# A change to a kernel

A Trainium2 kernel in raw Bass. Each change is traced through the code before it is run; then its result is given, and at the end why.

## The inputs

From the reference program:

~~~python
D_MODEL = 1024
BATCH = 1
SEQ = 1024
DEPTH = 1
DEC_BATCH = 8
DEC_SEQ = 4
PAST_LEN = 8192
PAGE_SIZE = 128
D_MIX = 2 * D_MODEL
D_SSM = D_MIX // 2
SSM_HEAD_DIM = 64
SSM_HEADS = D_SSM // SSM_HEAD_DIM
SSM_GROUPS = 2
HEADS_PER_GROUP = SSM_HEADS // SSM_GROUPS
SSM_STATE = 128
CONV_K = 4
C_CONV = D_SSM + 2 * SSM_GROUPS * SSM_STATE
SSD_CHUNK = 128
D_SG = D_MIX - D_SSM
SG_CHUNK = 128
SG_HEADS = 8
SG_HEAD_DIM = D_SG // SG_HEADS
IN_COLS = D_SSM + C_CONV + SSM_HEADS + 2 * D_SG
N_EXPERT_GROUPS = 4
EXPERTS_PER_GROUP = 8
N_EXPERTS = N_EXPERT_GROUPS * EXPERTS_PER_GROUP
TOP_K = 2
D_FF_EXPERT = D_MODEL // 2
MOE_BLOCK = 128
EPS = 1e-6
kernel_name = 'hymba_ssd_gmlp_hiermoe_step'
~~~

The reference program's inputs, by name, type and shape:

~~~text
x_prompt: float32 [1, 1024, 1024]
x_sample: float32 [8, 4, 1024]
state_conv: float32 [1, 8, 3, 1536]
state_ssm: float32 [1, 8, 2, 8, 64, 128]
norm_mix_w: float32 [1, 1024]
w_in: float32 [1, 1024, 4624]
conv_w: float32 [1, 4, 1536]
conv_b: float32 [1, 1536]
dt_bias: float32 [1, 16]
a_log: float32 [1, 16]
d_skip: float32 [1, 16]
ssm_norm_w: float32 [1, 1024]
sg_norm_w: float32 [1, 1024]
sg_w: float32 [1, 8, 128, 128]
sg_b: float32 [1, 8, 128]
w_out: float32 [1, 2048, 1024]
norm_ffn_w: float32 [1, 1024]
w_router_group: float32 [1, 1024, 4]
b_router_group: float32 [1, 4]
w_router_expert: float32 [1, 1024, 32]
b_router_expert: float32 [1, 32]
w_gate: float32 [1, 32, 1024, 512]
w_up: float32 [1, 32, 1024, 512]
w_down: float32 [1, 32, 512, 1024]
norm_final_w: float32 [1024]
~~~

## The kernel

This version passes the check below. Parts that the changes do not touch are left out, as marked.

~~~python
import math
from contextlib import ExitStack
import concourse.bass as bass
from concourse import mybir
ALU = mybir.AluOpType
ACT = mybir.ActivationFunctionType
AX = mybir.AxisListType
F32 = mybir.dt.float32
I32 = mybir.dt.int32
U32 = mybir.dt.uint32
F32R = mybir.dt.float32r
P = 128
D = 1024
KT = D // P
SEQ = 1024
DEC_B, DEC_S = 8, 4
TS = DEC_B * DEC_S
T = SEQ + TS
NT = SEQ // P
HEADS, HD, NSTATE, GROUPS = 16, 64, 128, 2
CONV_K = 4
C_CONV = D + 2 * GROUPS * NSTATE
SGH = 8
E, EG, EPG = 32, 4, 8
FF = D // 2
EPS = 1e-6
MAXBLK = -(-2 * T // P) + E
# ... lines 28 to 32 left out
CT_N = 12
N_TILES = 36
Q_Z, Q_V = 12, 20
def wait(eng, sem, value):
    if not (isinstance(value, int) and value <= 0):
        eng.wait_ge(sem, value)
def then_own(eng, ins, sem, value):
    ins.then_inc(sem, 1)
    eng.wait_ge(sem, value)
def rows_of(t):
    return TS if isinstance(t, int) and t == NT else P
def split_product(nc, acc, parts_l, parts_r, start, stop):
    (lh, ll), (rh, rl) = parts_l, parts_r
    nc.tensor.matmul(acc, lh, rh, start=start, stop=False)
    nc.tensor.matmul(acc, lh, rl, start=False, stop=False)
    return nc.tensor.matmul(acc, ll, rh, start=False, stop=stop)
# ... lines 49 to 53 left out
    def after(ins):
        done(ins)
        pool.wait_ge(C["const_made"], made[0])
    def select(t, pattern, base, mult, op=ALU.is_ge, fill=0.0):
        after(nc.gpsimd.affine_select(out=t, in_=t, compare_op=op, fill=fill, base=base, pattern=pattern,
                                      channel_multiplier=mult))
# ... lines 60 to 63 left out
    for name, step, mult, op in (("le", 1, -1, ALU.is_ge), ("lt", 1, -1, ALU.is_gt), ("gt", -1, 1, ALU.is_gt)):
# ... lines 65 to 88 left out
SMALL_AT = 152320
ARENA = 203904
TABLES_AT = 194560
PLACE_AT = SMALL_AT + 20480
GROUP = 3
def front(nc, A, S, C, bank):
    with ExitStack() as ctx:
        def sem(name):
            return ctx.enter_context(nc.semaphore(name))
        at = S["at"]
        used = [SMALL_AT]
        def own(name, shape, dt=F32):
            t = at(name, used[0], shape, dt)
            used[0] += -(-4 * math.prod(shape[1:]) // 32) * 32
            assert used[0] <= ARENA, (name, used[0])
            return t
# ... lines 105 to 145 left out
        tail = own("tail", [P, CT_N, DEC_B + 1, CONV_K - 1])
# ... lines 147 to 158 left out
        def late(name, shape):
            t = at(name, spare[0], shape)
            spare[0] += -(-4 * math.prod(shape[1:]) // 32) * 32
            assert spare[0] <= old_conv_at + 2464, name
            return t
# ... lines 164 to 168 left out
        run, dtk = S["run"], S["dtk"]
# ... lines 170 to 182 left out
        hn = [at("hn0", SMALL_AT, [P, D]), at("hn1", SMALL_AT + 7168, [P, D])]
        junk = at("junk", SMALL_AT + 11264, [P, D])
# ... lines 185 to 198 left out
        zeroed, consts_done = sem("zeroed"), sem("consts_done")
        out_stored = sem("front_out_stored")
# ... lines 201 to 205 left out
        yo_used, yd_used, gated, y_rms, yn_ready = (sem(n) for n in ("yo_used", "yd_used", "gated", "y_rms", "yn_ready"))
# ... lines 207 to 213 left out
        late_loaded = sem("late_loaded")
# ... lines 215 to 224 left out
        tail_stored, dve_own, act_own = sem("tail_stored"), sem("dve_own"), sem("act_own")
# ... lines 226 to 240 left out
        def rows(t):
            return slice(t * P, t * P + rows_of(t))
        block = ctx.enter_context(nc.Block())
        @block.sync
        def _(sp):
            def load_w(q):
                sp.dma_start(w[q % 2][:], A["w_in_tiles"][q]).then_inc(w_loaded[q % 2], 16)
            def load_x(t):
                src = xs if t == NT else xp[rows(t), :]
# ... lines 250 to 439 left out
        def _(pe):
# ... lines 441 to 473 left out
            def turn(q):
# ... lines 475 to 479 left out
                for g in range(3):
# ... lines 481 to 486 left out
                    for s in range(4 if g < 2 else 1):
                        t = 4 * g + s
                        r = rows_of(t)
                        dst = bank[3 + g][:, s * P:(s + 1) * P] if t < NT else bank[5][0:TS, 384:512]
                        last = nc.tensor.transpose(dst, feat[j][:, t * P:t * P + r], C["ident"][:])
# ... lines 492 to 506 left out
                last = nc.tensor.transpose(bank[6][0:r, 32 * t:32 * t + 32], dt_raw[:, rows(t)], C["ident"][0:32, 0:32])
# ... lines 508 to 514 left out
            for q in range(3, Q_V):
# ... lines 516 to 529 left out
                if q == Q_Z + 3:
                    pe.wait_ge(seg_ready, 1)
                    acc = bank[6][0:TS, :].rearrange("p (h l) -> p h l", h=HEADS)
# ... lines 533 to 564 left out
                        last = nc.tensor.transpose(banks[half][:, q * P:q * P + r], y_t[0:r, k * P:(k + 1) * P], C["ident"][0:r, 0:r])
                    last.then_inc(yT_psum, 1)
            for i in range(NT):
# ... lines 568 to 577 left out
                def sums(quarters):
                    for q in quarters:
                        if q >= 2:
                            pe.wait_ge(seg_exp, 4 * i + q)
                        acc = bank[6 + q % 2][:].rearrange("p (h l) -> p h l", h=4)
                        nc.tensor.matmul(acc, gt_r[:], seg_h[:, 4 * q:4 * q + 4, :], start=True, stop=False)
                        nc.tensor.matmul(acc, gt_r[:], seg_l[:, 4 * q:4 * q + 4, :], start=False, stop=True).then_inc(seg_psum, 1)
                def diag(hd):
# ... lines 586 to 668 left out
                        last = nc.tensor.transpose(banks[half][:, q * P:q * P + r], hn[t % 2][0:r, k * P:(k + 1) * P], C["ident"][0:r, 0:r])
# ... lines 670 to 676 left out
            def counts(g):
                pe.wait_ge(assigned, g + 1)
                acc = bank[7][:, 0:E * (GROUP + 1)].rearrange("p (t e) -> p t e", e=E)
# ... lines 680 to 743 left out
                                last = nc.tensor.transpose(bank[6 + c // 4][0:TS, (c % 4) * P:(c % 4 + 1) * P], yoT_s[:, c, :], C["ident"][:])
# ... lines 745 to 773 left out
        def _(act):
            links = [0]
            S["act_own"] = act_own, links
            def after(ins):
                links[0] += 1
                then_own(act, ins, act_own, links[0])
            def norm_stats(t):
# ... lines 781 to 784 left out
                nc.scalar.activation(stat[j][0:r, 1:2], stat[j][0:r, 0:1], ACT.Sqrt, bias=C["eps"][0:r, :],
                                     scale=1.0 / D).then_inc(rms_done, 1)
# ... lines 787 to 1018 left out
        def _(dve):
            for j in range(2):
                nc.vector.memset(raw[j][:, 0:3], 0.0).then_inc(zeroed, 1)
            links = [0]
# ... lines 1023 to 1026 left out
            def after(ins):
                linked(ins)
                dve.wait_ge(dve_own, links[0])
# ... lines 1030 to 1094 left out
            def dt_begin():
                dve.wait_ge(dt_psum, NB3 + 1)
                got = bank[6][:, 0:32 * (NT + 1)].rearrange("p (t c) -> p t c", c=32)
# ... lines 1098 to 1196 left out
            for i in range(NT):
# ... lines 1198 to 1232 left out
                for g in range(GROUPS):
# ... lines 1234 to 1237 left out
                    ins = nc.vector.tensor_tensor(y[:, s], y[:, s], z[:, s], ALU.mult)
# ... lines 1239 to 1265 left out
            def finish_sg(t):
# ... lines 1267 to 1270 left out
                for q in range(2):
                    dve.wait_ge(sv_psum, 2 * t + q + 1)
                    hs = slice(4 * q, 4 * q + 4)
                    got = bank[6 + q][:].rearrange("p (h t) -> p h t", h=4)[:, :, 0:r]
                    if r == P:
                        ins = nc.vector.tensor_tensor(ysgt[:, hs, :], got, sgb[:, hs, :], ALU.add)
                    else:
                        for hh in range(4):
                            seqs = lambda s: s.rearrange("p (b s) -> p b s", s=DEC_S)
                            ins = nc.vector.tensor_tensor(seqs(ysgt[:, 4 * q + hh, 0:TS]), seqs(got[:, hh, :]),
# ... lines 1281 to 1327 left out
            def route(g):
                t0 = GROUP * g
                tiles = slice(t0, t0 + GROUP)
# ... lines 1331 to 1366 left out
            def gates(g):
                tiles = slice(GROUP * g, GROUP * (g + 1))
# ... lines 1369 to 1377 left out
                after(nc.vector.tensor_tensor(S["gate"][:, tiles, :], top, wide(r1[:, 3, :], 2), ALU.mult))
            def count(g):
                tiles = slice(GROUP * g, GROUP * (g + 1))
                dve.wait_ge(count_psum, g + 1)
                wait(dve, counted, g)
                got = bank[7][:, 0:E * (GROUP + 1)].rearrange("p (t e) -> p t e", e=E)
                after(nc.vector.tensor_tensor(S["before"][:, tiles, :], got[:, 0:GROUP, :], run[:].unsqueeze(1).to_broadcast([P, GROUP, E]), ALU.add))
                nc.vector.tensor_tensor(run[:], got[:, GROUP, :], run[:], ALU.add).then_inc(counted, 1)
            def place(g):
                tiles = slice(GROUP * g, GROUP * (g + 1))
                if g == 0:
                    dve.wait_ge(old_stored, 16 * DEC_B)
# ... lines 1390 to 1401 left out
                dve.wait_ge(dve_own, links[0])
# ... lines 1403 to 1421 left out
            for g in range(3):
                for k in range(16):
                    if g == 0:
                        if k == 0:
                            dve.wait_ge(late_loaded, 32)
# ... lines 1427 to 1464 left out
        def _(pool):
# ... lines 1466 to 1468 left out
            def store_turned(q, dst, col):
                j = 0 if q >= Q_V else q % 2
                pool.wait_ge(tr_free, 3 * turn_of(q) + 3)
                pool.dma_start(dst[0:SEQ, col:col + P].rearrange("(t p) c -> p t c", p=P), stage[j][:, 0:NT, :]).then_inc(stage_stored[j], 16)
                pool.dma_start(dst[SEQ:T, col:col + P], stage[j][0:TS, NT, :]).then_inc(stage_stored[j], 16)
            def segs(i):
                pool.wait_ge(seg_psum, 4 * i + 1)
                for seg, part in ((seg_h, dta_h), (seg_l, dta_l)):
                    ins = nc.gpsimd.tensor_tensor(seg[:], C["le"][:].unsqueeze(1).to_broadcast([P, HEADS, P]),
# ... lines 1478 to 1484 left out
            for q in range(Q_V - 1):
# ... lines 1486 to 1493 left out
                if q == Q_Z + 1:
                    pool.wait_ge(consts_done, N_CONSTS)
                    for seg, part in ((seg_hs, dta_h), (seg_ls, dta_l)):
                        ins = nc.gpsimd.tensor_tensor(seg[:], le_s[:].unsqueeze(1).to_broadcast([TS, HEADS, TS]),
# ... lines 1498 to 1512 left out
            for i in range(NT):
# ... lines 1514 to 1523 left out
                wait(pool, gated, i)
# ... lines 1525 to 1546 left out
def experts(nc, A, S, C, bank):
    with ExitStack() as ctx:
        def sb(name, shape, dt=F32):
            return ctx.enter_context(nc.sbuf_tensor(name, shape, dt))
        def sem(name):
            return ctx.enter_context(nc.semaphore(name))
        at = S["at"]
        used = [TABLES_AT]
        def own(name, shape, dt=F32):
            t = at(name, used[0], shape, dt)
            used[0] += -(-4 * math.prod(shape[1:]) // 32) * 32
            assert used[0] <= ARENA, (name, used[0])
            return t
        N_ASG = 2 * (NT + 1)
        over = own("over", [P, E, NT + 1])
        n_blk, blk_end, row0 = own("n_blk", [P, E]), own("blk_end", [P, E]), own("row0", [P, E])
# ... lines 1563 to 1573 stand in the diff
        wgu, wd, wgu_h = (S[n] for n in ("wgu", "wd", "wgu_h"))
        wgu_l = at("wgu_l", 104448, [P, KT, 2, FF], F32R)
# ... lines 1576 to 1584 stand in the diff
        src_ready, dst_ready, xg_loaded = sem("src_ready"), sem("dst_ready"), sem("xg_loaded")
        gu_split, gu_used = sem("gu_split"), sem("gu_used")
        down_high, down_split, down_used = sem("down_high"), sem("down_split"), sem("down_used")
        x_high, h_high = sem("xb_high"), sem("h_high")
        silu_done, hid_ready = sem("silu_done"), sem("hid_ready")
# ... lines 1590 to 1596 stand in the diff
            return eng.value_load(blk_i[0:1, MAXBLK:MAXBLK + 1], min_val=MINBLK - 3, max_val=MAXBLK - 3)
        @block.sync
        def _(sp):
            def expert(i):
                e = sp.value_load(blk_i[0:1, bass.ds(i, 1)], min_val=0, max_val=E - 1)
                return bass.ds(e, 1)
            def load_gate_up(i):
                e = expert(i)
                at = [held(sp, i * 4 + (p - 3)) for p in range(4)]
                for p in range(4):
                    wait(sp, gu_split, at[p])
                    sp.dma_start(wgu[:, 2 * p:2 * p + 2].rearrange("p k n f -> p (k n f)"), A["w_gate_up"][e, p].rearrange("e p f -> p (e f)")).then_inc(gate_up_loaded[p], 16)
            def load_down(i):
                e = expert(i)
                at = [held(sp, i * 4 + (p - 3)) for p in range(4)]
# ... lines 1612 to 1636 stand in the diff
                                    bounds_check=T - 1, oob_is_err=False).then_inc(xg_loaded, 16)
            m = blocks_but_three(pool)
            def gather(i):
                wait(pool, xg_loaded, i * 16)
                then_own(pool, nc.gpsimd.tensor_copy(src[:], of_row[:, 0, bass.ds(i, 1)]), src_ready, i)
                wait(pool, xT_psum, i * 2)
                pool.sem_inc(holder, 1)
                pool.indirect_dma_start(out=xg[:], out_offset=None, in_=S["hn"],
# ... lines 1645 to 1669 stand in the diff
                pe.wait_ge(xg_loaded, i * 16 + 16)
                wait(pe, xT_done, i)
                for half in range(2):
                    for q in range(4):
                        last = nc.tensor.transpose(bank[4 + half][:, q * P:(q + 1) * P], xg[:, (4 * half + q) * P:(4 * half + q + 1) * P],
                                                   C["ident"][:])
                    last.then_inc(xT_psum, 1)
            def gate_up(i):
                wait(pe, hid_ready, i)
                for k in range(KT):
                    if k % 2 == 0:
                        pe.wait_ge(gu_split, i * 4 + (k // 2 + 1))
# ... lines 1682 to 1686 left out
                    if k % 2:
                        last.then_inc(gu_used, 1)
            def turn_hid(i):
                pe.wait_ge(hid_ready, i + 1)
                for f in range(FF // P):
                    last = nc.tensor.transpose(bank[6][:, f * P:(f + 1) * P], hid[:, f * P:(f + 1) * P], C["ident"][:])
                last.then_inc(hT_psum, 1)
            def down(i, first=2, turn_hid_at=None):
                pe.wait_ge(hT_done, i + 1)
                parts = (hT_h, hT_l) if first == 2 else (last_h, last_l)
                wait(pe, y_done, i if first == 2 else 0)
                for f in range(FF // P):
                    if f == turn_hid_at:
                        turn_hid(i + 1)
                    pe.wait_ge(down_split, i * 4 + (f + 1))
# ... lines 1702 to 1704 left out
                                             start=(f == 0), stop=(f == FF // P - 1))
                    last.then_inc(down_used, 1)
            for a in range(N_ASG):
                if a % (2 * GROUP) == 0 and a < 4 * GROUP + 1:
                    pe.wait_ge(placed, 1 if a < 4 * GROUP else 2)
                r = P if a < 2 * NT else TS
# ... lines 1711 to 1717 stand in the diff
            gate_up(0)
            turn_x(1)
            turn_hid(0)
            with pe.Fori(1, m + 1) as i:
                gate_up(i)
                turn_x(i + 1)
                down(i - 1)
                turn_hid(i)
# ... lines 1726 to 1731 stand in the diff
                for p in pieces:
                    act.wait_ge(gate_up_loaded[p], i * 16 + 16)
                    wait(act, gu_used, i * 4 + (p - 3))
                    s = slice(2 * p, 2 * p + 2)
                    nc.scalar.copy(wgu_h[:, s], wgu[:, s]).then_inc(gu_high, 1)
            def high_down(i, pieces=range(4)):
                for p in pieces:
                    act.wait_ge(down_loaded[p], i * 16 + 16)
                    wait(act, down_used, i * 4 + (p - 3))
                    nc.scalar.copy(wd_h[:, p, :], wd[:, p, :]).then_inc(down_high, 1)
            def high_x(i):
                act.wait_ge(xT_psum, i * 2 + 2)
                wait(act, gu_used, i * 4)
                nc.scalar.copy(xh[:], S["banks45"][:].rearrange("p (k t) -> p k t", k=KT)).then_inc(x_high, 1)
            def silu(i):
                act.wait_ge(gu_used, i * 4 + 4)
                wait(act, hid_ready, i)
                nc.scalar.activation(act_g[:], bank[0][:, :], ACT.Silu).then_inc(silu_done, 1)
            def high_hid(i, part=hT_h):
                act.wait_ge(hT_psum, i + 1)
                wait(act, down_used, i * 4 if part is hT_h else 0)
                nc.scalar.copy(part[:], bank[6][:].rearrange("p (k t) -> p k t", k=4)).then_inc(h_high, 1)
            high_x(0)
            m = blocks_but_three(act) + 1
            def block_of(i):
                high_gate_up(i + 1, range(3))
                silu(i)
                high_x(i + 1)
                high_gate_up(i + 1, range(3, 4))
                high_down(i)
                high_hid(i)
            block_of(0)
            with act.Fori(1, m + 1) as i:
                block_of(i)
            silu(m + 1)
# ... lines 1767 to 1772 stand in the diff
            def after(ins):
                links[0] += 1
                then_own(dve, ins, chain, links[0])
            after(nc.vector.tensor_tensor(over[:], S["run"][:].unsqueeze(2).to_broadcast([P, E, NT + 1]),
                                          C["row_step"][:].unsqueeze(1).to_broadcast([P, E, NT + 1]), ALU.is_gt))
            after(nc.vector.tensor_reduce(n_blk[:], over[:], AX.X, ALU.add))
# ... lines 1779 to 1782 left out
            def blocks_of(a0, a1):
# ... lines 1784 to 1788 left out
                nc.vector.tensor_tensor(in_block[:, a0:a1, :], C["column_no"][:, 0:WIDE].unsqueeze(1).to_broadcast([P, n, WIDE]),
                                        of_block[:, a0:a1].unsqueeze(2).to_broadcast([P, n, WIDE]), ALU.is_equal).then_inc(placed, 1)
            def place_last():
# ... lines 1792 to 1796 left out
                tiles = slice(2 * GROUP, 3 * GROUP)
# ... lines 1798 to 1810 left out
            nc.vector.tensor_scalar(blk_i[:, MAXBLK:], blk_end[0:1, E - 1:E], -3.0, None, ALU.add).then_inc(table_ready, 1)
            after(nc.vector.tensor_scalar(ended[:], blk_end[0:MAXBLK, :], C["row_no"][0:MAXBLK, :], None, ALU.is_le))
            after(nc.vector.tensor_reduce(blk_col[:], ended[:], AX.X, ALU.add))
            nc.vector.tensor_scalar(blk_col[:], blk_col[:], float(E - 1), None, ALU.min).then_inc(blk_ready, 1)
            dve.wait_ge(rows_psum, 1)
            signed = of_row_f[:, 1, :]
            after(nc.vector.tensor_copy(signed, bank[0][:, 0:MAXBLK]))
            after(nc.vector.tensor_scalar(of_row_f[:, 2, :], signed, 0.0, float(4 * T), ALU.is_equal, ALU.mult))
            after(nc.vector.scalar_tensor_tensor(out=of_row_f[:, 0, :], in0=signed, scalar=-1.0, in1=signed, op0=ALU.mult, op1=ALU.max))
            after(nc.vector.scalar_tensor_tensor(out=of_row_f[:, 0, :], in0=of_row_f[:, 0, :], scalar=-1.0, in1=of_row_f[:, 2, :],
# ... lines 1821 to 1835 stand in the diff
                for p in pieces:
                    dve.wait_ge(gu_high, i * 4 + (p + 1))
                    s = slice(2 * p, 2 * p + 2)
                    nc.vector.tensor_tensor(wgu_l[:, s], wgu[:, s], wgu_h[:, s].bitcast(F32), ALU.subtract).then_inc(gu_split, 1)
            def low_x(i):
                dve.wait_ge(x_high, i + 1)
                nc.vector.tensor_tensor(xl[:], S["banks45"][:].rearrange("p (k t) -> p k t", k=KT), xh[:].bitcast(F32), ALU.subtract).then_inc(xT_done, 1)
            def low_down(i, pieces=range(4)):
                for p in pieces:
                    dve.wait_ge(down_high, i * 4 + (p + 1))
                    nc.vector.tensor_tensor(wd_l[:, p, :], wd[:, p, :], wd_h[:, p, :].bitcast(F32), ALU.subtract).then_inc(down_split, 1)
            def low_hid(i, parts=(hT_h, hT_l)):
                dve.wait_ge(h_high, i + 1)
                nc.vector.tensor_tensor(parts[1][:], bank[6][:].rearrange("p (k t) -> p k t", k=4), parts[0][:].bitcast(F32),
                                        ALU.subtract).then_inc(hT_done, 1)
# ... lines 1851 to 1854 left out
            def block_of(i, first=False):
                low_gate_up(i + 1, range(3))
                gated(i)
                low_x(i + 1)
                low_gate_up(i + 1, range(3, 4))
                low_down(i)
                if not first:
                    unload_y(i - 1)
                low_hid(i)
# ... lines 1864 to 1991 stand in the diff
        def sb(name, shape, dt=F32):
            return ctx.enter_context(nc.sbuf_tensor(name, shape, dt))
        C = {
            "ident": sb("ident", [P, P]), "eps": sb("eps", [P, 1]), "ones": sb("ones", [P, P]), "le": sb("le", [P, P]),
            "lt": sb("lt", [P, P]), "gt": sb("gt", [P, P]), "same": sb("same", [TS, TS]),
            "repeat": sb("repeat", [DEC_S, TS]),
            "expert_no": sb("expert_no", [P, E]), "row_step": sb("row_step", [P, NT + 1]),
            "row_no": sb("row_no", [P, 1]), "token_no": sb("token_no", [P, NT + 1, 2]), "column_no": sb("column_no", [P, P]),
            "const_made": ctx.enter_context(nc.semaphore("const_made")), "holder": ctx.enter_context(nc.semaphore("holder")),
# ... lines 2001 to 2003 left out
        bank = [pair[b // 2][:, 512 * (b % 2):512 * (b % 2 + 1)] for b in range(8)]
        S["banks23"], S["banks45"] = pair[1], pair[2]
        S["gate"] = sb("gate", [P, NT + 1, 2])
        S["hot"] = sb("hot", [P, NT + 1, 2, E])
        S["before"] = sb("before", [P, NT + 1, E])
        S["run"] = sb("run", [P, E])
# ... lines 2010 to 2012 left out
        def at(name, offset, shape, dt=F32):
            return nc.alloc_sbuf_tensor_at(name, shape, dt, offset=base + offset)
        S["at"] = at
        S["place"] = at("place", PLACE_AT, [P, 2 * (NT + 1), P], F32R)
        S["wgu"], S["wd"] = at("wgu", 0, [P, KT, 2, FF]), at("wd", 32768, [P, FF // P, D])
        S["wgu_h"] = at("wgu_h", 57344, [P, KT, 2, FF], F32R)
        for name, parts in (("gate_up_loaded", 4), ("down_loaded", 4)):
# ... lines 2020 to 2033 stand in the diff
    w = w_in[0]
    z, xbc, u, v = w[:, :COL_X], w[:, COL_X:COL_DT], w[:, COL_U:COL_U + D], w[:, COL_U + D:]
    pairs = [part[:, i * P:(i + 1) * P] for i in range(NT) for part in (v, u)]
    columns = np.concatenate([xbc, z, *pairs], axis=1)
    return {
        "x_prompt": x_prompt, "x_sample": x_sample,
# ... lines 2040 to 2054 left out
def kernel(**inputs):
# ... lines 2056 to 2060 left out
    arrays, A = {}, {}
    for name, a in laid_out(_np, **inputs).items():
        arrays[f"in_{name}"] = _np.ascontiguousarray(a)
        A[name] = nc.dram_tensor(f"in_{name}", a.shape, _mybir.dt.from_np(a.dtype), kind="ExternalInput").ap()
    for name, shape in OUTPUTS.items():
        A[name] = nc.dram_tensor(f"out_{name}", shape, F32, kind="ExternalOutput").ap()
    S = {name: nc.dram_tensor(f"scratch_{name}", shape, F32, kind='Internal').ap() for name, shape in SCRATCH.items()}
    program(nc, A, S)
    r = _run(nc, [arrays], core_ids=[0])
# ... lines 2070 to 2076 stand in the diff
~~~

## The check

Each version is built for the chip and then run in the instruction-level simulator with its race detector on. The run must end, and the outputs must be finite and agree with the reference within bounds. A version can fail by a data race, a semaphore race, a deadlock, NaN or inf, wrong values, a read of memory that it has not written, or a refusal by the build. The simulator fills memory that was never written with NaN and refuses most reads of bytes that still belong to an earlier tile.

## Change 1, to the kernel above

~~~diff
--- before.py
+++ after.py
@@ -1563,11 +1563,21 @@
         ended = own("ended", [MAXBLK, E])
         blk_col = own("blk_col", [MAXBLK, 1])
         blk_i = own("blk_i", [1, MAXBLK + 1], I32)
+        of_expert_at = used[0]
         of_expert, of_block = own("of_expert", [P, N_ASG, E]), own("of_block", [P, N_ASG])
         in_block = own("in_block", [P, N_ASG, WIDE], F32R)
         of_row_f = own("of_row_f", [P, 3, MAXBLK])
-        of_row = own("of_row", [P, 2, MAXBLK], I32)
+        of_row = own("of_row", [P, 3, MAXBLK], I32)
         src, dst = own("src", [P, 1], I32), own("dst", [P, 1], I32)
+        end_at = [of_expert_at]
+        def late(name, shape, dt=F32):
+            t = at(name, end_at[0], shape, dt)
+            end_at[0] += -(-4 * math.prod(shape[1:]) // 32) * 32
+            assert end_at[0] <= of_expert_at + 4 * N_ASG * E, name
+            return t
+        in_last, out_row_f = late("in_last", [P, NT + 1, 2]), late("out_row_f", [P, NT + 1])
+        out_row, late_row = late("out_row", [P, NT + 1], I32), late("late_row", [P, 2, 2], I32)
+        late_gate, st = late("late_gate", [P, 2, 2]), late("st_f", [P, NT + 3, 4])
         act_g, hid, xg = at("act_g", 49152, [P, FF]), at("hid", 51200, [P, FF]), at("xg", 53248, [P, D])
         xh, xl = at("xh_blk", 92160, [P, KT, P], F32R), at("xl_blk", 96256, [P, KT, P], F32R)
         yb = at("yb", 100352, [P, D])
@@ -1576,9 +1586,18 @@
         wd_h, wd_l = at("wd_h", 137216, [P, FF // P, D], F32R), at("wd_l", 153600, [P, FF // P, D], F32R)
         hT_h, hT_l = at("hT_h", 169984, [P, FF // P, P], F32R), at("hT_l", 172032, [P, FF // P, P], F32R)
         last_h, last_l = at("last_h", 92160, [P, FF // P, P], F32R), at("last_l", 96256, [P, FF // P, P], F32R)
+        w_final, h_first = at("w_final", 190464, [P, D]), at("h_first", 174080, [P, FIRST, D])
+        h_rest = at("h_rest", 0, [P, NT + 1 - FIRST, D])
+        yy = [at(f"yy{t}", o, [P, 2, D]) for t, o in enumerate((20480, 57344, 104448, 65536, 112640, 73728, 120832, 81920, 129024))]
+        junk = at("junkf", 169984, [P, D])
+        diag = [at("diag0", 90112, [P, 2, 2, P]), at("diag1", 49152, [P, 2, 2, P])]
+        h = [h_first[:, t, :] if t < FIRST else h_rest[:, t - FIRST, :] for t in range(NT + 1)]
+        h += [wgu[:, KT - 1].rearrange("p n f -> p (n f)"), xg[:]]
+        yy = [y[:] for y in yy] + [wd[:, 0:2, :], wd[:, 2:4, :]]
+        gate = [S["gate"][:, t, :] for t in range(NT + 1)] + [late_gate[:, j, :] for j in range(2)]
         table_ready = sem("table_ready")
         chain, begun = S["dve_own"]
-        blk_ready, blk_psum = sem("blk_ready"), sem("blk_psum")
+        blk_ready = sem("blk_ready")
         placed = sem("placed")
         zeroed, rows_psum, rows_ready = sem("zeroed"), sem("rows_psum"), sem("rows_ready")
         gate_up_loaded, down_loaded, gu_high = S["gate_up_loaded"], S["down_loaded"], S["gu_high"]
@@ -1590,7 +1609,21 @@
         xT_psum, xT_done = sem("xTb_psum"), sem("xTb_done")
         hT_psum, hT_done = sem("hT_psum"), sem("hT_done")
         y_done, y_stored = sem("y_done"), sem("y_stored")
+        loaded = [sem(f"final_loaded{t}") for t in range(NT)]
+        loaded, loaded_at = loaded + [loaded[1]], [48 + 32, 64, 32, 32, 32, 32, 32, 32, 64]
+        late_loaded, out_stored = sem("late_loaded"), sem("out_stored")
+        summed, rms, out_ready = (sem(n) for n in ("summed", "rms", "out_ready"))
+        diag_ready, pe_summed = sem("diag_ready"), sem("pe_summed")
         holder = C["holder"]
+        def live(t):
+            return TS if t == NT else P
+        def psum_of(t, half):
+            return bank[(0, 6, 2, 4)[ON_PE.index(t)] + half][:, :]
+        def is_loaded(eng, t):
+            if t <= NT:
+                eng.wait_ge(loaded[t], loaded_at[t])
+            else:
+                eng.wait_ge(late_loaded, 64 * (t - NT))
         block = ctx.enter_context(nc.Block())
         def blocks_but_three(eng):
             eng.wait_ge(table_ready, 2)
@@ -1612,25 +1645,41 @@
                 for p in range(4):
                     wait(sp, down_split, at[p])
                     sp.dma_start(wd[:, p, :], A["w_down"][e, p * P:(p + 1) * P, :].rearrange("e p d -> p (e d)")).then_inc(down_loaded[p], 16)
+            for t in range(2):
+                rows, n = ((slice(0, SEQ), P), (slice(SEQ, T), TS))[t]
+                tiles = slice(0, NT) if t == 0 else slice(NT, NT + 1)
+                sp.dma_start(S["gates"][rows, :].rearrange("(t p) k -> p t k", p=n), S["gate"][0:n, tiles, :]).then_inc(loaded[0], 16)
             m = blocks_but_three(sp) + 1
             load_gate_up(1)
+            sp.wait_ge(rows_ready, 1)
+            sp.dma_start(w_final[:], A["norm_final_w"][0].partition_broadcast(P)).then_inc(loaded[0], 16)
+            for t in range(FIRST):
+                sp.dma_start(h[t], S["h"][t * P:t * P + P, :]).then_inc(loaded[t], 16)
             with sp.Fori(0, m) as i:
                 load_gate_up(i + 2)
                 load_down(i + 1)
+            def load_h(t):
+                sp.dma_start(h[t][0:live(t), :], S["h"][t * P:t * P + live(t), :]).then_inc(loaded[t], 16)
+            sp.wait_ge(gu_split, m * 4 + 8)
+            sp.sem_inc(holder, 1)
+            load_h(NT)
+            load_h(4)
             load_down(m + 1)
-            sp.dma_start(S["w_final"][:], A["norm_final_w"][0].partition_broadcast(P)).then_inc(S["final_loaded"][0], 16)
-            sp.wait_ge(rows_ready, 1)
-            for j in range(FIRST):
-                sp.dma_start(S["h_final"][:, j, :], S["h"][j * P:(j + 1) * P, :]).then_inc(S["final_loaded"][j], 16)
-            sp.wait_ge(gu_split, m * 4 + 8)
-            for t in range(FIRST, NT + 1):
-                sp.dma_start(S["h_late"][0:rows_of(t), t - FIRST, :], S["h"][t * P:t * P + rows_of(t), :]).then_inc(S["final_loaded"][t], 16)
+            for t in (5, 6, 7):
+                load_h(t)
+            picked = S["picked"].rearrange("(k t) d -> t k d", k=2)
             sp.wait_ge(y_stored, m * 16 + 32)
-            sp.sem_inc(holder, 1)
+            for t in (8, 1, 0, 2, 3, 4, 5, 6, 7):
+                used = 0 if t == 0 else (t + 1) // 2
+                if used:
+                    sp.wait_ge(gu_used, m * 4 + (4 + used))
+                sp.sem_inc(holder, 1)
+                sp.dma_start(yy[t][0:live(t)], picked[t * P:t * P + live(t)]).then_inc(loaded[t], 16)
         @block.gpsimd
         def _(pool):
             nc.gpsimd.memset(xg[:], 0.0).then_inc(zeroed, 1)
-            pool.wait_ge(zeroed, 1)
+            nc.gpsimd.memset(yb[:], 0.0).then_inc(zeroed, 1)
+            pool.wait_ge(zeroed, 2)
             pool.wait_ge(rows_ready, 1)
             pool.indirect_dma_start(out=xg[:], out_offset=None, in_=S["hn"],
                                     in_offset=bass.IndirectOffsetOnAxis(ap=of_row[:, 0, 0:1], axis=0),
@@ -1645,25 +1694,69 @@
                                         in_offset=bass.IndirectOffsetOnAxis(ap=src[:], axis=0),
                                         bounds_check=T - 1, oob_is_err=False).then_inc(xg_loaded, 16)
             def scatter(i):
-                wait(pool, y_stored, i * 16)
-                then_own(pool, nc.gpsimd.tensor_copy(dst[:], of_row[:, 1, bass.ds(i, 1)]), dst_ready, i + 1)
+                pool.wait_ge(y_stored, i * 16 + 32)
+                then_own(pool, nc.gpsimd.tensor_copy(dst[:], of_row[:, 1, bass.ds(i, 1)]), dst_ready, i + 3)
                 pool.wait_ge(y_done, i + 1)
                 pool.sem_inc(holder, 1)
                 pool.indirect_dma_start(out=S["picked"], out_offset=bass.IndirectOffsetOnAxis(ap=dst[:], axis=0),
                                         in_=yb[:], in_offset=None, bounds_check=2 * T - 1, oob_is_err=False).then_inc(y_stored, 16)
             gather(1)
+            for j in range(2):
+                if j:
+                    pool.wait_ge(y_stored, 16)
+                then_own(pool, nc.gpsimd.tensor_copy(dst[:], of_row[:, 1, bass.ds(m + (1 + j), 1)]), dst_ready, j + 1)
+                pool.indirect_dma_start(out=S["picked"], out_offset=bass.IndirectOffsetOnAxis(ap=dst[:], axis=0),
+                                        in_=yb[:], in_offset=None, bounds_check=2 * T - 1, oob_is_err=False).then_inc(y_stored, 16)
             gather(2)
             with pool.Fori(1, m + 1) as i:
                 gather(i + 2)
                 scatter(i - 1)
             scatter(m)
+            last = m + 2
+            pool.wait_ge(rows_ready, 2)
+            then_own(pool, nc.gpsimd.memset(late_gate[:], 0.0), zeroed, 3)
+            for j in range(2):
+                nc.gpsimd.tensor_copy(late_row[:, j, 0:1], of_row[:, 0, bass.ds(m + (1 + j), 1)]).then_inc(zeroed, 1)
+                nc.gpsimd.tensor_copy(late_row[:, j, 1:2], of_row[:, 2, bass.ds(m + (1 + j), 1)]).then_inc(zeroed, 1)
+            pool.wait_ge(zeroed, 7)
+            is_loaded(pool, 0)
+            def late_gather(j, out, table, k=0):
+                pool.indirect_dma_start(out=out, out_offset=None, in_=table,
+                                        in_offset=bass.IndirectOffsetOnAxis(ap=late_row[:, j, k:k + 1], axis=0),
+                                        bounds_check=(2 * T if k else T) - 1, oob_is_err=False).then_inc(late_loaded, 16)
+            def store(n):
+                t = ORDER[n]
+                r = live(t)
+                rows = out_row[0:r, t:t + 1] if t <= NT else late_row[:, t - NT - 1, 0:1]
+                pool.wait_ge(out_ready, n + 2)
+                pool.indirect_dma_start(out=A["y"], out_offset=bass.IndirectOffsetOnAxis(ap=rows, axis=0), in_=h[t][0:r, :],
+                                        in_offset=None, bounds_check=T - 1, oob_is_err=False).then_inc(out_stored, 16)
+            pool.wait_ge(gu_split, m * 4 + 12)
+            pool.sem_inc(holder, 1)
+            late_gather(0, late_gate[:, 0, :], S["gates"])
+            late_gather(0, h[NT + 1], S["h"])
             scatter(m + 1)
-            last = m + 2
-            then_own(pool, nc.gpsimd.tensor_copy(src[:], of_row[:, 1, bass.ds(last, 1)]), dst_ready, last + 1)
+            pool.wait_ge(down_split, m * 4 + 12)
+            pool.wait_ge(y_stored, m * 16 + 64)
+            pool.sem_inc(holder, 1)
+            for k in range(2):
+                late_gather(0, yy[NT + 1][:, k, :], S["picked"], k)
+            then_own(pool, nc.gpsimd.tensor_copy(src[:], of_row[:, 1, bass.ds(last, 1)]), dst_ready, last + 3)
             pool.wait_ge(y_done, last + 1)
             pool.sem_inc(holder, 1)
             pool.indirect_dma_start(out=S["picked"], out_offset=bass.IndirectOffsetOnAxis(ap=src[:], axis=0),
                                     in_=xg[:], in_offset=None, bounds_check=2 * T - 1, oob_is_err=False).then_inc(y_stored, 16)
+            store(0)
+            pool.wait_ge(y_stored, m * 16 + 80)
+            pool.wait_ge(late_loaded, 64)
+            pool.sem_inc(holder, 1)
+            late_gather(1, late_gate[:, 1, :], S["gates"])
+            late_gather(1, h[NT + 2], S["h"])
+            for k in range(2):
+                late_gather(1, yy[NT + 2][:, k, :], S["picked"], k)
+            for n in range(1, NT + 3):
+                store(n)
+            pool.wait_ge(out_stored, 16 * (NT + 3))
         @block.tensor
         def _(pe):
             def turn_x(i):
@@ -1711,7 +1804,7 @@
                 last = nc.tensor.matmul(bank[0][:, 0:WIDE], S["place"][0:r, a, :], in_block[0:r, a, :], start=(a == 0), stop=(a == N_ASG - 1))
             last.then_inc(rows_psum, 1)
             pe.wait_ge(blk_ready, 1)
-            nc.tensor.matmul(bank[1][0:1, 0:MAXBLK], blk_col[:], C["ident"][0:MAXBLK, 0:MAXBLK], start=True, stop=True).then_inc(blk_psum, 1)
+            nc.tensor.matmul(bank[1][0:1, 0:MAXBLK], blk_col[:], C["ident"][0:MAXBLK, 0:MAXBLK], start=True, stop=True).then_inc(rows_psum, 1)
             pe.wait_ge(rows_ready, 1)
             m = blocks_but_three(pe) + 1
             turn_x(0)
@@ -1726,6 +1819,19 @@
             gate_up(m + 1)
             down(m, turn_hid_at=2)
             down(m + 1, first=4)
+            for n, t in enumerate(ON_PE):
+                is_loaded(pe, t)
+                if n == 0:
+                    pe.wait_ge(diag_ready, 8)
+                    pe.wait_ge(hT_done, m + 2)
+                if n >= 2:
+                    pe.wait_ge(y_done, m + (n - 1))
+                for half in range(2):
+                    s = slice(half * 512, (half + 1) * 512)
+                    acc = psum_of(t, half)
+                    nc.tensor.matmul(acc, C["ident"][:], h[t][:, s], start=True, stop=False)
+                    nc.tensor.matmul(acc, diag[n // 2][:, n % 2, 0, :], yy[t][:, 0, s], start=False, stop=False)
+                    nc.tensor.matmul(acc, diag[n // 2][:, n % 2, 1, :], yy[t][:, 1, s], start=False, stop=True).then_inc(pe_summed, 1)
         @block.scalar
         def _(act):
             def high_gate_up(i, pieces):
@@ -1767,6 +1873,25 @@
             high_down(m + 1, range(2))
             high_hid(m + 1, last_h)
             high_down(m + 1, range(2, 4))
+            act_own, links = S["act_own"]
+            def after(ins):
+                links[0] += 1
+                then_own(act, ins, act_own, links[0])
+            act.wait_ge(down_used, m * 4 + 4)
+            act.sem_inc(holder, 1)
+            for t in ORDER:
+                r = live(t)
+                if t in ON_PE:
+                    for half in range(2):
+                        act.wait_ge(pe_summed, 2 * ON_PE.index(t) + half + 1)
+                        after(nc.scalar.activation(junk[:, half * 512:(half + 1) * 512], psum_of(t, half), ACT.Square,
+                                                   accum_out=st[:, t, 2 * half:2 * half + 1]))
+                    after(nc.scalar.activation(st[:, t, 2:3], st[:, t, 2:3], ACT.Identity, bias=C["eps"][:], scale=1.0 / D))
+                    nc.scalar.activation(st[:, t, 1:2], st[:, t, 0:1], ACT.Sqrt, bias=st[:, t, 2:3], scale=1.0 / D).then_inc(rms, 1)
+                else:
+                    act.wait_ge(summed, ON_DVE.index(t) + 1)
+                    after(nc.scalar.activation(junk[0:r, :], h[t][0:r, :], ACT.Square, accum_out=st[0:r, t, 0:1]))
+                    nc.scalar.activation(st[0:r, t, 1:2], st[0:r, t, 0:1], ACT.Sqrt, bias=C["eps"][0:r, :], scale=1.0 / D).then_inc(rms, 1)
         @block.vector
         def _(dve):
             links = begun
@@ -1821,15 +1946,16 @@
                                                  op0=ALU.add, op1=ALU.add))
             after(nc.vector.tensor_scalar(of_row_f[:, 2, :], signed, 0.0, float(T), ALU.is_lt, ALU.mult))
             after(nc.vector.tensor_tensor(of_row_f[:, 1, :], of_row_f[:, 0, :], of_row_f[:, 2, :], ALU.add))
-            nc.vector.tensor_copy(of_row[:], of_row_f[:, 0:2, :]).then_inc(rows_ready, 1)
-            dve.wait_ge(blk_psum, 1)
+            nc.vector.tensor_copy(of_row[:, 0:2, :], of_row_f[:, 0:2, :]).then_inc(rows_ready, 1)
+            dve.wait_ge(rows_psum, 2)
             nc.vector.tensor_copy(blk_i[:, 0:MAXBLK], bank[1][0:1, 0:MAXBLK]).then_inc(table_ready, 1)
+            nc.vector.tensor_scalar(of_row[:, 2, :], of_row_f[:, 0, :], float(T), None, ALU.add).then_inc(rows_ready, 1)
             def gated(i):
                 dve.wait_ge(silu_done, i + 1)
                 wait(dve, hT_psum, i)
                 nc.vector.tensor_tensor(hid[:], act_g[:], bank[1][:, :], ALU.mult).then_inc(hid_ready, 1)
             def unload_y(i):
-                wait(dve, y_stored, i * 16)
+                dve.wait_ge(y_stored, i * 16 + 32)
                 dve.wait_ge(down_used, i * 4 + 4)
                 nc.vector.tensor_copy(yb[:], S["banks23"][:]).then_inc(y_done, 1)
             def low_gate_up(i, pieces):
@@ -1864,128 +1990,78 @@
             block_of(0, first=True)
             with dve.Fori(1, m + 1) as i:
                 block_of(i)
-            gated(m + 1)
-            low_down(m + 1, range(2))
-            low_hid(m + 1, (last_h, last_l))
-            unload_y(m)
-            low_down(m + 1, range(2, 4))
-            dve.wait_ge(down_used, (m + 1) * 4 + 4)
-            nc.vector.tensor_copy(xg[:], S["banks45"][:]).then_inc(y_done, 1)
-FIRST = 4
-ON_PE = [1, 3, 5, 7]
-ORDER = [8, 0, 1, 2, 3, 4, 5, 6, 7]
-def combine(nc, A, S, C, bank):
-    with ExitStack() as ctx:
-        def sb(name, shape, dt=F32):
-            return ctx.enter_context(nc.sbuf_tensor(name, shape, dt))
-        def sem(name):
-            return ctx.enter_context(nc.semaphore(name))
-        at = S["at"]
-        yy = [at(f"yy{t}", 49152 + 8192 * t, [P, 2, D]) for t in range(NT + 1)]
-        h = [S["h_final"][:, t, :] if t < FIRST else S["h_late"][:, t - FIRST, :] for t in range(NT + 1)]
-        w = S["w_final"]
-        junk = at("junkf", 122880, [P, D])
-        st = at("st_f", 126976, [P, NT + 1, 4])
-        diag = at("diag", 20480, [P, len(ON_PE), 2, P])
-        loaded, loaded_at = S["final_loaded"], [48, 64, 32, 32, 32, 32, 32, 32, 64]
-        out_stored = sem("out_stored")
-        summed, rms, out_ready = (sem(n) for n in ("summed", "rms", "out_ready"))
-        diag_ready, pe_summed = sem("diag_ready"), sem("pe_summed")
-        on_dve = [t for t in ORDER if t not in ON_PE]
-        block = ctx.enter_context(nc.Block())
-        @block.sync
-        def _(sp):
-            for t in (8, 1, 0, 3, 2, 5, 4, 7, 6):
-                r = rows_of(t)
-                sp.dma_start(yy[t][0:r], S["picked"].rearrange("(k t) d -> t k d", k=2)[t * P:t * P + r]).then_inc(loaded[t], 16)
-        @block.gpsimd
-        def _(pool):
-            for n, t in enumerate(ORDER):
-                r = rows_of(t)
-                pool.wait_ge(out_ready, n + 1)
-                dst = A["y_sample"] if r == TS else A["y_prompt"][t * P:t * P + r, :]
-                pool.dma_start(dst, h[t][0:r, :]).then_inc(out_stored, 16)
-            pool.wait_ge(out_stored, 16 * (NT + 1))
-        def psum_of(t, half):
-            return bank[2 * (ON_PE.index(t) % 4) + half]
-        @block.tensor
-        def _(pe):
-            pe.wait_ge(diag_ready, 2 * len(ON_PE))
-            for n, t in enumerate(ON_PE):
-                pe.wait_ge(loaded[t], loaded_at[t])
-                for half in range(2):
-                    s = slice(half * 512, (half + 1) * 512)
-                    acc = psum_of(t, half)[:, :]
-                    nc.tensor.matmul(acc, C["ident"][:], h[t][:, s], start=True, stop=False)
-                    nc.tensor.matmul(acc, diag[:, n, 0, :], yy[t][:, 0, s], start=False, stop=False)
-                    nc.tensor.matmul(acc, diag[:, n, 1, :], yy[t][:, 1, s], start=False, stop=True).then_inc(pe_summed, 1)
-        @block.scalar
-        def _(act):
-            act_own, links = S["act_own"]
-            def after(ins):
-                links[0] += 1
-                then_own(act, ins, act_own, links[0])
-            for t in ORDER:
-                r = rows_of(t)
-                if t in ON_PE:
-                    for half in range(2):
-                        act.wait_ge(pe_summed, 2 * ON_PE.index(t) + half + 1)
-                        after(nc.scalar.activation(junk[:, half * 512:(half + 1) * 512], psum_of(t, half)[:, :], ACT.Square,
-                                                   accum_out=st[:, t, 2 * half:2 * half + 1]))
-                    after(nc.scalar.activation(st[:, t, 2:3], st[:, t, 2:3], ACT.Identity, bias=C["eps"][:], scale=1.0 / D))
-                    nc.scalar.activation(st[:, t, 1:2], st[:, t, 0:1], ACT.Sqrt, bias=st[:, t, 2:3], scale=1.0 / D).then_inc(rms, 1)
-                else:
-                    act.wait_ge(summed, on_dve.index(t) + 1)
-                    after(nc.scalar.activation(junk[0:r, :], h[t][0:r, :], ACT.Square, accum_out=st[0:r, t, 0:1]))
-                    nc.scalar.activation(st[0:r, t, 1:2], st[0:r, t, 0:1], ACT.Sqrt, bias=C["eps"][0:r, :], scale=1.0 / D).then_inc(rms, 1)
-        @block.vector
-        def _(dve):
-            dve_own, links = S["dve_own"]
-            def after(ins):
-                links[0] += 1
-                then_own(dve, ins, dve_own, links[0])
+            def make_diag(n):
+                for k in range(2):
+                    nc.vector.tensor_scalar(diag[n // 2][:, n % 2, k, :], C["ident"][:], gate[ON_PE[n]][:, k:k + 1], None, ALU.mult).then_inc(diag_ready, 1)
             def add(t):
-                r = rows_of(t)
-                dve.wait_ge(loaded[t], loaded_at[t])
+                r = live(t)
+                is_loaded(dve, t)
                 for k in range(2):
-                    ins = nc.vector.scalar_tensor_tensor(out=h[t][0:r, :], in0=yy[t][0:r, k, :], scalar=S["gate"][0:r, t, k:k + 1],
+                    ins = nc.vector.scalar_tensor_tensor(out=h[t][0:r, :], in0=yy[t][0:r, k, :], scalar=gate[t][0:r, k:k + 1],
                                                          in1=h[t][0:r, :], op0=ALU.mult, op1=ALU.add)
                     if k == 0:
                         after(ins)
                     else:
                         ins.then_inc(summed, 1)
             def norm(t):
-                r = rows_of(t)
+                r = live(t)
                 dve.wait_ge(rms, ORDER.index(t) + 1)
                 after(nc.vector.reciprocal(st[0:r, t, 3:4], st[0:r, t, 1:2]))
                 if t in ON_PE:
                     for half in range(2):
                         s = slice(half * 512, (half + 1) * 512)
-                        ins = nc.vector.scalar_tensor_tensor(out=h[t][:, s], in0=psum_of(t, half)[:, :], scalar=st[:, t, 3:4], in1=w[:, s],
+                        ins = nc.vector.scalar_tensor_tensor(out=h[t][:, s], in0=psum_of(t, half), scalar=st[:, t, 3:4], in1=w_final[:, s],
                                                              op0=ALU.mult, op1=ALU.mult)
                 else:
-                    ins = nc.vector.scalar_tensor_tensor(out=h[t][0:r, :], in0=h[t][0:r, :], scalar=st[0:r, t, 3:4], in1=w[0:r, :],
+                    ins = nc.vector.scalar_tensor_tensor(out=h[t][0:r, :], in0=h[t][0:r, :], scalar=st[0:r, t, 3:4], in1=w_final[0:r, :],
                                                          op0=ALU.mult, op1=ALU.mult)
                 ins.then_inc(out_ready, 1)
-            for n, t in enumerate(ON_PE):
-                for k in range(2):
-                    nc.vector.tensor_scalar(diag[:, n, k, :], C["ident"][:], S["gate"][:, t, k:k + 1], None, ALU.mult).then_inc(diag_ready, 1)
+            flat_last = in_last[:].rearrange("p t k -> p (t k)")
+            after(nc.vector.tensor_scalar(flat_last, of_block[:], 2.0, blk_end[:, E - 1:E], ALU.add, ALU.is_ge))
+            after(nc.vector.tensor_reduce(out_row_f[:], in_last[:], AX.X, ALU.max))
+            after(nc.vector.tensor_scalar(out_row_f[:], out_row_f[:], float(4 * T), -1.0, ALU.mult, ALU.add))
+            nc.vector.tensor_tensor(out_row[:], out_row_f[:], C["token_no"][:, :, 0], ALU.add).then_inc(out_ready, 1)
+            make_diag(0)
+            make_diag(1)
+            gated(m + 1)
+            low_down(m + 1, range(2))
+            low_hid(m + 1, (last_h, last_l))
+            dve.wait_ge(hid_ready, m + 2)
+            make_diag(2)
+            make_diag(3)
+            unload_y(m)
+            low_down(m + 1, range(2, 4))
             add(NT)
+            dve.wait_ge(down_used, (m + 1) * 4 + 4)
+            nc.vector.tensor_copy(xg[:], S["banks45"][:]).then_inc(y_done, 1)
+            add(1)
+            norm(NT)
             add(0)
-            norm(NT)
-            for t in range(2, NT, 2):
-                add(t)
-                norm(t - 2)
-                norm(t - 1)
-            norm(NT - 2)
-            norm(NT - 1)
+            norm(1)
+            norm(0)
+            add(3)
+            norm(2)
+            norm(3)
+            add(5)
+            norm(4)
+            norm(5)
+            add(9)
+            norm(9)
+            norm(6)
+            add(10)
+            norm(10)
+            norm(7)
+FIRST = 4
+ON_PE = [2, 4, 6, 7]
+ON_DVE = [8, 1, 0, 3, 5, 9, 10]
+ORDER = [8, 1, 0, 2, 3, 4, 5, 9, 6, 10, 7]
 OUTPUTS = {
-    "y_prompt": (SEQ, D), "y_sample": (TS, D), "conv_tail": (P, CT_N, DEC_B + 1, CONV_K - 1),
+    "y": (T, D), "conv_tail": (P, CT_N, DEC_B + 1, CONV_K - 1),
     "ssm_prompt": (NSTATE, D), "ssm_sample": (DEC_B, NSTATE, D), "sg_v_sample": (TS, D),
 }
 SCRATCH = {
     "z": (T, D), "xb": (T, D + GROUPS * NSTATE), "bct": (2 * GROUPS * NSTATE, T), "uT": (D, T), "v": (T, D), "yT": (D, T),
-    "h": (T, D), "hn": (T, D), "picked": (2 * T, D),
+    "h": (T, D), "hn": (T, D), "picked": (2 * T, D), "gates": (T, 2),
 }
 def program(nc, A, S):
     with ExitStack() as ctx:
@@ -2020,14 +2096,7 @@
             S[name] = [ctx.enter_context(nc.semaphore(f"{name}{p}")) for p in range(parts)]
         S["gu_high"] = ctx.enter_context(nc.semaphore("gu_high"))
         front(nc, A, S, C, bank)
-        S["w_final"] = at("w_final", 190464, [P, D])
-        S["h_final"] = at("h_final", 174080, [P, FIRST, D])
-        S["h_late"] = at("h_late", 0, [P, NT + 1 - FIRST, D])
-        late = [ctx.enter_context(nc.semaphore(f"f_loaded{t}")) for t in (4, 5, 7, 6)]
-        first = [ctx.enter_context(nc.semaphore(f"final_loaded{j}")) for j in range(FIRST)]
-        S["final_loaded"] = first + [late[0], late[1], late[3], late[2], first[1]]
         experts(nc, A, S, C, bank)
-        combine(nc, A, S, C, bank)
 def laid_out(np, x_prompt, x_sample, state_conv, state_ssm, norm_mix_w, w_in, conv_w, conv_b, dt_bias, a_log, d_skip,
              ssm_norm_w, sg_norm_w, sg_w, sg_b, w_out, norm_ffn_w, w_router_group, b_router_group, w_router_expert,
              b_router_expert, w_gate, w_up, w_down, norm_final_w):
@@ -2070,7 +2139,7 @@
     got = {name: r.results[0][f"out_{name}"] for name in OUTPUTS}
     tail = got["conv_tail"].transpose(2, 3, 1, 0).reshape(1, DEC_B + 1, CONV_K - 1, C_CONV)
     state = (GROUPS, HEADS // GROUPS, HD, NSTATE)
-    return (got["y_prompt"].reshape(1, SEQ, D), got["y_sample"].reshape(DEC_B, DEC_S, D), tail[:, 0:1],
+    return (got["y"][0:SEQ].reshape(1, SEQ, D), got["y"][SEQ:].reshape(DEC_B, DEC_S, D), tail[:, 0:1],
             got["ssm_prompt"].T.reshape(1, 1, *state), tail[:, 1:],
             got["ssm_sample"].transpose(0, 2, 1).reshape(1, DEC_B, *state),
             got["sg_v_sample"].reshape(1, DEC_B, DEC_S, D))
~~~

### Trace

**1. Hunks in order.**
- 1563: `of_row` gains a third row; `in_last`, `out_row_f`, `out_row`, `late_row`, `late_gate`, `st` are laid over `of_expert`.
- 1576: `w_final`, `h_first`, `h_rest`, nine `yy`, `junk`, two `diag` at fixed offsets; `h[9]`=`wgu[:,7]`, `h[10]`=`xg`, `yy[9..10]`=halves of `wd`; `blk_psum` removed.
- 1590: new semaphores, `loaded_at`, `psum_of`, `is_loaded`.
- 1612: sync stores `gates` and loads `w_final`, `h`, `yy`; gpsimd zeroes `yb`.
- 1645: two zero scatters, `y_stored` +32, `dst_ready` +2, late gathers, indirect stores to `y`.
- 1711/1821: `rows_psum` counts to 2; `of_row[:,2]` increments `rows_ready`.
- 1726, 1767, 1864: `combine` moves into the PE, ACT and DVE tails.
- Rest: outputs merged, scratch `gates`.

**2. Indices.** Pool has m = B−3 for B blocks; the other engines have m' = B−2. The last block is m'+1 = m+2.

**3. `loaded` totals.** `loaded[0]`: gates 32, `w_final` 16, h0 16, yy0 16, total 80. `loaded[1]`: h1, h8, yy8, yy1, total 64, waited at 64 for tiles 1 and 8. The others total 32. Every wait is a full total.

**4. `rows_ready` with two increments.** Both come from DVE in queue order. DVE writes `of_row[:,2]` after `rows_psum>=2`; pool reads it after `rows_ready>=2`. It reads `of_row_f[:,0]`, which an `after` fenced. `rows_psum`: both increments are matmuls, which the Trainium skill, "TensorE: Matmul & The Clock Gate", says complete in program order. No ambiguity.

**5. `y_stored` by hand.** Zero scatter j=0 gives 16; j=1 waits 16 and gives 32. `scatter(i)` waits 16i+32 and gives 16i+48. `scatter(m+1)` gives 16m+64, the last gives 16m+80. `unload_y(0)` waits 32, so `yb` stays zero until both zero scatters finish. `dst_ready`: 1, 2, then i+3; the last is m+5 = last+3. Sync waits 16m'+32 = 16m+48, that is `scatter(m)` done. One DMA is in flight at a time.

**6. `yy` loads over dead buffers.** Sync has seen `gu_split>=4m'+8` (all `wgu` reads by ACT and DVE finished).
- yy0 at 20480..28672 is `wgu` k=5,6; `h_rest` is 0..20480; `h[9]` is 28672..32768. Disjoint.
- yy8 (129024, `wgu_l` k=6,7): used=4, `gu_used>=4m'+8`. yy1 (57344, `wgu_h` k=0,1): piece 0, used=1. yy2: `wgu_l` piece 0, used=1. yy3/yy4: piece 1, used=2. yy5/yy6: used=3. yy7: used=4. All match.

**7. `yy` loads against `scatter(m+1)` into `picked`.** Question: are the read of all `picked` rows and the write of block m+1's rows ordered? `scatter(m+1)` waits `y_done>=m+2`, from `unload_y(m')`. Sync issues the yy loads after `scatter(m)` only and never waits on 16m+64. Backwards: `unload_y(m')` follows `make_diag(0..3)`, `gated`, `low_down`, `low_hid`; none waits on any `loaded`. Pool does run `is_loaded(pool, 0)` before `scatter(m+1)`, and 80 includes yy0 complete. That orders tile 0 only. Sync issued yy8 and yy1 before yy0, but the Trainium skill, "DMA: Bandwidth & Descriptors", states that completion is not FIFO per issuing engine, and yy2..yy7 are issued later. So the reads of `picked` for tiles 1..8 and the write by `scatter(m+1)` are unordered. If block m+1 holds at least one assignment, its rows belong to real tokens, and those rows fall in tiles 1..8 unless all its tokens lie in tile 0. The design tolerates either value, since `out_row` pushes those tokens past `bounds_check`, yet the two accesses touch the same DRAM bytes with no ordering: a data race.

**8. The last scatter.** It waits `y_done>=m+3`, after `add(NT)` with `loaded[1]>=64`, so tiles 0, 1, 8 are ordered. yy2..yy7 are not waited on by DVE before that point. Same race for block m+2's rows.

**9. Aliases over `of_expert`.** Bytes: 96+64+64+32+32+192 = 480, under 4·18·32 = 2304. `in_last` is written by DVE long after the readers in lines 1784–1810, which are left out; many `after` fences lie between. `late_gate` is memset before the gathers (`zeroed` 3, then 7). `of_row` grows 192 bytes; `WIDE` is not printed, so the total cannot be formed.

**10. `diag`.** diag0 at 90112..92160 lies between `wgu_h` and `xh`: free. diag1 at 49152..51200 overlays `act_g`; DVE waits `hid_ready>=m'+2` first, which closes `gated`'s read. PE waits `diag_ready>=8`.

**11. PE sums and banks.** Tile 2 uses banks 0,1, read by `silu`/`gated` (ordered by `turn_hid`'s `hid_ready`). Tile 4 uses banks 6,7, after `hT_done>=m'+2`. Tile 6 uses banks 2,3: `y_done>=m'+1` is `unload_y(m')`. Tile 7 uses banks 4,5: `y_done>=m'+2` is the `xg` copy. Each bank has ACT read before DVE read through `rms`.

**12. `junk` over `hT_h`/`hT_l`.** ACT waits `down_used>=4m'+4`; `down(m'+1)` reads `last_h/last_l`. Safe.

**13. Late gathers.** `yy[9]` into `wd` follows `down_split>=4m+12`, the final count 4B. `h[10]`=`xg` follows `y_stored>=16m+80`. `late_loaded>=64` is waited by pool before the second four are issued, so 64 and 128 are unambiguous. Skipped rows: `h[9]`, `wd`, `xg` hold finite data under their own names, and gates are zero there.

**14. Deadlock.** `store(0)` waits `out_ready>=2` from `norm(8)`: needs `add(8)`, the `xg` copy, `add(1)`, all independent of later pool work. `add(9)` needs gathers issued before `store(0)`. `add(10)` needs gathers issued before `store(1)`. ACT order 8,1,0,2,3,4,5,9,6,10,7 matches DVE's `norm` order and `ON_DVE` matches the `add` order. `is_loaded(pool,0)` needs yy0, which needs `scatter(m)` and `gu_used`, both earlier. No cycle.

**15. Values.** `of_block+2>=blk_end` marks the last two blocks if `of_block` is the zero-based index; its lines are left out. A token in both late blocks is stored twice to `y`: `store(7)` then `store(9)`, with no wait on `out_stored` between. At `store(7)` the block m+2 row was still zero, so the order matters, and these two DRAM writes are unordered as well. That needs a token holding both blocks, so it depends on the data. For tile 8, `out_row` uses only rows 0:32.

**16. Weighing.** Counts, banks and SBUF aliases close. Unordered pairs remain in DRAM: the yy2..yy7 reads of `picked` against `scatter(m+1)` and the last scatter (steps 7, 8), present on nearly any routing, then the possible double store to `y` (step 15). The Trainium skill does not say how the race detector treats indirect writes to DRAM; the printed lines show no semaphore for these pairs. The forecast is a data race on `picked`.

Verdict before the run: it fails with a data race (chance of passing: 30 in 100).

### Result

The version failed with a data race.

~~~text
RaceCondition: Single-core race (core 0)
WRITE(scratch_picked) without proper synchronization with prior op READ(scratch_picked) that updates final_loaded4 to 32, but this WRITE only waited on final_loaded4 >= 16. Both are SDMA packets (numbered per (queue, engine) ring, over the whole run, in the order their producers registered them): prior is packets on HWDGE queue of SP (qSPDynamicHW) engines 0,1,2,3,4,5,6,7,8,9,10,11,12,13,14,15 (#507 on engine 0); current is packet #122 on SWDGE queue 0 (qPoolDynamic) engine 0: different DMA queues, and nothing but a waited semaphore orders packets across queues. Remedy: wait the earlier DMA's  [cut]
Prior Instruction I-9165 :  SP DMACopy out=[dt.float32@yy4_8921_set:[[2048, 128], [1024, 2], [1, 1024]]] in=[dt.float32@scratch_picked_set+524288:[[1024, 128], [1081344, 2], [1, 1024]]] queue=qSPDynamicHW mode=Copy oob_is_err=True cce_op=AluOpType.bypass single_packet=False ant_dge_precooked=True  update:S[final_loaded4]+=16
Current Instruction I-9360 :  PL DMACopy out=[dt.float32@scratch_picked_set:[[1024, 2112], [1, 1024]]] in=[dt.float32@yb_8906_set:[[1024, 128], [1, 1024]], dt.int32@dst_8894_set:[[1, 128], [1, 1]], R[Pool_val_2111_9358]] queue=qPoolDynamic mode=Copy oob_is_err=False cce_op=AluOpType.bypass single_packet=False ant_dge_precooked=False  update:S[y_stored]+=16
~~~

## Trying a fix

Step 7 found it: `final_loaded4` reaches 32 with yy4's read of `picked`, while the write from `yb` has only 16 behind it. Pool needs every `loaded` total before `scatter(m + 1)`, `late_loaded` 64 before the last scatter, and `out_stored` between stores (step 15).

~~~diff
--- before.py
+++ after.py
@@ -1730,4 +1730,5 @@
                 rows = out_row[0:r, t:t + 1] if t <= NT else late_row[:, t - NT - 1, 0:1]
                 pool.wait_ge(out_ready, n + 2)
+                wait(pool, out_stored, 16 * n)
                 pool.indirect_dma_start(out=A["y"], out_offset=bass.IndirectOffsetOnAxis(ap=rows, axis=0), in_=h[t][0:r, :],
                                         in_offset=None, bounds_check=T - 1, oob_is_err=False).then_inc(out_stored, 16)
@@ -1736,4 +1737,6 @@
             late_gather(0, late_gate[:, 0, :], S["gates"])
             late_gather(0, h[NT + 1], S["h"])
+            for t in range(1, NT):
+                is_loaded(pool, t)
             scatter(m + 1)
             pool.wait_ge(down_split, m * 4 + 12)
@@ -1743,4 +1746,5 @@
                 late_gather(0, yy[NT + 1][:, k, :], S["picked"], k)
             then_own(pool, nc.gpsimd.tensor_copy(src[:], of_row[:, 1, bass.ds(last, 1)]), dst_ready, last + 3)
+            pool.wait_ge(late_loaded, 64)
             pool.wait_ge(y_done, last + 1)
             pool.sem_inc(holder, 1)
@@ -1749,5 +1753,4 @@
             store(0)
             pool.wait_ge(y_stored, m * 16 + 80)
-            pool.wait_ge(late_loaded, 64)
             pool.sem_inc(holder, 1)
             late_gather(1, late_gate[:, 1, :], S["gates"])
~~~

The loop reaches the full totals of tiles 1 to 7, and tile 8 shares `loaded[1]` at 64, so both late scatters follow all reads by sync. Those loads need only `scatter(m)` and `gate_up`, so no cycle appears. `late_loaded` 64 and `16 * n` count only DMAs already issued. The risk is a second fault hidden by the first, in left-out lines or in the overlaid buffers; the counts that are printed close. Chance of passing: 72 in 100.

The patched version passed the check.

The check found no race in the patched version, which was not run on a chip. The loop cures the reported one. The `late_loaded` and `out_stored` waits were not tested alone. `wait(pool, out_stored, 16 * n)` orders more than the rows written need: only `store(9)` has to wait, for `store(7)`, but now no two stores overlap. "need only `scatter(m)` and `gate_up`" is false: sync's earlier `load_down(m + 1)` also waits for `down_split`.

## Why change 1 failed

The deciding rule is in the message: between DMAs on different queues, only a waited semaphore gives an order.

Before the change sync had the same `y_stored` wait, but 16m+48 was then the final total, so no scatter followed the `yy` loads. The two zero scatters move it to 16m+80.

By the code, likely only the checker objects to the reported race: the contested rows hold zero or the result, and `out_row` pushes those tokens past `bounds_check` (`of_block`'s lines are left out; chip not run). The loop in the patch orders these accesses, but likely changes no output.

The trace in hindsight. Step 7 decided it: the loads of `yy2` to `yy7` are unordered against `scatter(m + 1)`. Step 7 is false in counting tiles 8 and 1 as unordered. Sync issues them before `yy0`, a 128-partition load that runs on all 16 DMA engines, and each engine's semaphore increment lands only after that engine's earlier writes, so `is_loaded(pool, 0)` covers them. The message agrees: it credits the write with the `h` load, issued before `yy0`, although no printed wait on that semaphore precedes the scatter.

Step 15 is false in "the block m+2 row was still zero". Tile 9's gathers from `picked` are issued before the last scatter, and the failing version waits for `late_loaded >= 64` only after it. The row may be zero or written, a further unordered pair that the trace missed. The patched version moves that wait ahead of the last scatter; no run shows this pair by itself.

The result settles step 16's doubt: the detector does check indirect writes to DRAM. No run reported the races of steps 8 and 15.

Step 9 (readers of `of_expert`), step 15 (`of_block`) and step 2 (DVE's `m`) rested on left-out lines.

To carry over. When a final stage is pulled forward to overlap the last scatters into a DRAM scratch tensor, recount every unchanged wait against the semaphore's new final total. Check that each later scatter is ordered after every load that reads bytes it may write, through a wait for that load's full count or for another that implies it, as `yy0`'s does for tiles 8 and 1. This holds even where the rows read are discarded afterwards.
